# A change to a kernel

A Trainium2 kernel in Tile. Each change is traced through the code before it is run; then its result is given, and at the end why.

## The inputs

From the reference program:

~~~python
D_MODEL = 1024
BATCH = 1
SEQ = 1024
DEPTH = 1
DA_HEADS = 8
DA_HEAD_DIM = 64
DA_V_DIM = 2 * DA_HEAD_DIM
DA_QK_WIDTH = 2 * DA_HEADS * DA_HEAD_DIM
DA_WIDTH = DA_HEADS * DA_V_DIM
GLA_HEADS = 4
GLA_K_DIM = 128
GLA_V_DIM = 256
GLA_QK_WIDTH = GLA_HEADS * GLA_K_DIM
GLA_WIDTH = GLA_HEADS * GLA_V_DIM
GLA_GATE_RANK = 16
GLA_GATE_NORMALIZER = 16.0
GLA_CHUNK = 64
MIX_WIDTH = DA_WIDTH + GLA_WIDTH
Q_BLOCK = 128
NORM_EPS = 1e-6
IN_SPLITS = (DA_QK_WIDTH, DA_QK_WIDTH, DA_WIDTH, DA_WIDTH,
             GLA_QK_WIDTH, GLA_QK_WIDTH, GLA_WIDTH, GLA_WIDTH, GLA_GATE_RANK)
IN_WIDTH = sum(IN_SPLITS)
kernel_name = "hymba_diffattn_gla_sandwich"
_drawn_inputs = setup_inputs
def setup_inputs(seed: int = 0) -> dict:
    key = jax.random.key(seed)
    ks = jax.random.split(key, 14)
    f32 = jnp.float32
    L = DEPTH
    return {
        "x": jax.random.normal(ks[0], (BATCH, SEQ, D_MODEL), f32),
        "pre_norm_g": 1.0 + 0.02 * jax.random.normal(ks[1], (L, D_MODEL), f32),
        "post_norm_g": 1.0 + 0.02 * jax.random.normal(ks[2], (L, D_MODEL), f32),
        "w_in": jax.random.normal(ks[3], (L, D_MODEL, IN_WIDTH), f32) * D_MODEL ** -0.5,
        "w_gk_up": jax.random.normal(ks[4], (L, GLA_GATE_RANK, GLA_QK_WIDTH), f32) * GLA_GATE_RANK ** -0.5,
        "b_gk": 0.01 * jax.random.normal(ks[5], (L, GLA_QK_WIDTH), f32),
        "lambda_q1": 0.1 * jax.random.normal(ks[6], (L, DA_HEAD_DIM), f32),
        "lambda_k1": 0.1 * jax.random.normal(ks[7], (L, DA_HEAD_DIM), f32),
        "lambda_q2": 0.1 * jax.random.normal(ks[8], (L, DA_HEAD_DIM), f32),
        "lambda_k2": 0.1 * jax.random.normal(ks[9], (L, DA_HEAD_DIM), f32),
        "attn_subln_g": 1.0 + 0.02 * jax.random.normal(ks[10], (L, DA_V_DIM), f32),
        "gla_norm_g": 1.0 + 0.02 * jax.random.normal(ks[11], (L, GLA_V_DIM), f32),
        "w_out": jax.random.normal(ks[12], (L, MIX_WIDTH, D_MODEL), f32) * MIX_WIDTH ** -0.5,
    }
def setup_inputs(seed=0):
    import zlib
    import numpy as np
    out = dict(_drawn_inputs(seed))
    spreads = {}
    factors = {'post_norm_g': 3.944,
     'b_gk': 8.0,
     'lambda_q1': 4.685,
     'lambda_k2': 8.0,
     'attn_subln_g': 5.6,
     'gla_norm_g': 5.111}
    for name, (base, spread) in spreads.items():
        noise = np.random.default_rng([zlib.crc32(name.encode()), seed]).standard_normal(out[name].shape)
        drawn = base * np.exp(spread * noise) if base else spread * noise
        out[name] = __import__('jax').numpy.asarray(drawn.astype(out[name].dtype))
    for name, factor in factors.items():
        out[name] = (out[name] * factor).astype(out[name].dtype)
    return out
~~~

## The kernel

This version passes the check below. Parts that the changes do not touch are left out, as marked.

~~~python
from contextlib import ExitStack
import concourse.bass as bass
import concourse.tile as tile
from concourse import mybir
from concourse.masks import make_identity
from concourse._compat import with_exitstack
F32 = mybir.dt.float32
F32R = mybir.dt.float32r
AF = mybir.ActivationFunctionType
ALU = mybir.AluOpType
PSUM = bass.MemoryType.PSUM
P = 128
S = 1024
D = 1024
NT = S // P
KT = D // P
HB = 4
DA_HEADS = 8
GLA_HEADS = 4
EPS = 1e-6
BIG = 1e30
LAM_INIT = 0.2
QA, KA, VA, GA, QB, KB, VB, GB, GKL = 0, 1024, 2048, 3072, 4096, 4608, 5120, 6144, 7168
GK_RANK = 16
QSCALE = 128.0 ** -0.5
# ... lines 26 to 43 left out
):
    nc = tc.nc
    act, dve, pool, pe, sp = nc.scalar, nc.vector, nc.gpsimd, nc.tensor, nc.sync
    def fp(t):
        return t.bitcast(F32)
    def cols(half):
        return slice(half * 512, half * 512 + 512)
    const = ctx.enter_context(tc.tile_pool(name="const", bufs=1))
    pre_g = const.tile([P, KT], F32, name="pre_g")
    ident = const.tile([P, P], F32, name="ident")
    make_identity(nc, ident)
    eps_t = const.tile([P, 1], F32, name="eps_t")
    pool.memset(eps_t, EPS)
    ones = const.tile([P, P], F32R, name="ones")
    pool.memset(fp(ones), 1.0)
    NZ = 512
    maskt = const.tile([P, NZ + P], F32, name="maskt")
# ... lines 61 to 65 left out
    dsteps = [const.tile([P, NT], F32, name=f"dstep{g}") for g in range(GLA_HEADS)]
    bgk = const.tile([P, GLA_HEADS], F32, name="bgk")
    sub_g = const.tile([P, 1], F32, name="sub_g")
    gla_g = const.tile([P, 2], F32, name="gla_g")
    lam = const.tile([P, 1], F32, name="lam")
    lams = const.tile([P, 2], F32, name="lams")
# ... lines 72 to 74 left out
    }
    v_d = [tc.dram_tile([2, P, NT, P], F32, name=f"v{h}_d") for h in range(DA_HEADS)]
    g_d = [tc.dram_tile([P, S], F32, name=f"g{h}_d") for h in range(DA_HEADS)]
    gq_d = [tc.dram_tile([3, P, S], F32, name=f"gq{g}_d") for g in range(GLA_HEADS)]
    gv_d = [tc.dram_tile([2, P, NT, P], F32, name=f"gv{g}_d") for g in range(GLA_HEADS)]
# ... lines 80 to 85 left out
    psum = ctx.enter_context(tc.tile_pool(name="psum", bufs=1, space=PSUM))
    def bank(i, shape, name):
        return psum.tile(shape, F32, tag=f"b{i}", name=name)
    free = list(range(8))
    def take_bank(shape, name):
        i = free.pop(0)
        return bank(i, shape, name), i
    def mm(*a, **k):
        tc.keep_in_program_order(pe.matmul(*a, **k))
    def tr(dst, src):
        tc.keep_in_program_order(pe.transpose(dst, src, ident))
    edge = ctx.enter_context(tc.tile_pool(name="edge", bufs=1, side="right"))
    pool.memset(edge.tile([P, 120], F32, name="edge"), 0.0)
    hw = ctx.enter_context(tc.tile_pool(name="hw", bufs=1, side="right", reuse_waits="tile"))
    hpool_cm = tc.tile_pool(name="hpool", bufs=1, side="right")
    hpool = hpool_cm.__enter__()
    H = {}
    def block(n):
        if n not in H:
            pool_h, pieces = (hpool, 1) if n in ("s3", "s4") else (hw, 2)
            H[n] = [
                [
                    pool_h.tile(
# ... lines 109 to 115 left out
    def at(part, j):
        per = HB // len(part)
        return part[j // per][:, j % per]
    for n in ("h11", "h12"):
        block(n)
    kp = ctx.enter_context(tc.tile_pool(name="kp", bufs=1))
    ap_cm = tc.tile_pool(name="ap", bufs=1)
    ap = ap_cm.__enter__()
    def t2k(tag, bufs, name, dt=F32, shape=(P, 512)):
        return ap.tile(list(shape), dt, tag=tag, name=name, bufs=bufs)
    def t_c(name):
        return t2k("c", 4, name)
    def t_st(name, dt=F32):
        return t2k("st", 4, name, dt)
# ... lines 130 to 138 left out
    def load_raw(p):
        if p < len(pairs) and p not in raws:
            c0 = pairs[p][2]
            raws[p] = []
            for kh in range(2):
                r = ap.tile([P, HB, 256], F32, tag="raw", name="w_raw", bufs=4)
                rows = slice(kh * 512, kh * 512 + 512)
                sp.dma_start(r, w_in[0, rows, c0 : c0 + 256].rearrange("(k p) c -> p k c", p=P))
                raws[p].append(r)
    EARLY = 5
# ... lines 149 to 160 left out
    LEAD = 8
    ws, early = {}, {}
    def load_early(p):
        c0 = pairs[p][2]
        r = kp.tile([P, 2, HB, P], F32, tag=f"ks{p % 2}", name="w_early")
        for kh in range(2):
            rows = slice(kh * 512, kh * 512 + 512)
            sp.dma_start(r[:, kh], w_in[0, rows, c0 : c0 + P].rearrange("(k p) c -> p k c", p=P))
        early[p] = r
    def prepare(i):
        if i >= len(order) or i in ws:
            return
        if i < 4:
            act_ins, dve_ins = normed[0]
            with tc.issue_after(act_ins.ins), tc.issue_after(dve_ins.ins):
                make_weights(i)
        else:
            make_weights(i)
    def make_weights(i):
# ... lines 180 to 197 left out
        w = ap.tile([P, 2, HB, P], F32R, tag="ring", name="w", bufs=NRING)
# ... lines 199 to 201 left out
    LEFT = {1: "h11", 2: "h12", 3: "s4", 4: "h22", 5: "s1", 6: "s2", 7: "s3"}
    NRING = 5
    def multiply(i, ps, start):
        hi, lo = H[LEFT[order[i][1]]]
        w = ws.pop(i)
        for j, (a, b) in enumerate(((0, hi), (1, hi), (0, lo))):
            for k in range(HB):
                mm(
                    ps, w[:, a, k, :], at(b, k),
                    start=(start and j == 0 and k == 0), stop=(j == 2 and k == HB - 1),
                    skip_group_check=not start,
                )
    later = []
    def after(steps, fn):
        later.append([steps, fn])
    def tick():
        for item in list(later):
            item[0] -= 1
            if item[0] <= 0:
                later.remove(item)
                item[1]()
    def turned(c, sink):
        def go():
            pt, i = take_bank([P, 4, P], "vtr")
            for j in range(4):
                tr(pt[:, j, :], c[:, j * P : (j + 1) * P])
            sink(pt)
            free.append(i)
        after(3 if made[0] < 16 else 2, go)
    decs = {}
    def take(kind, n, half, unit, c):
        cs = cols(half)
        if kind in ("QA", "KA"):
            h = n + unit
            ending = made[0] > len(order) - LEAD
            tag, bufs = ("raw", 4) if ending and order[made[0] - 1][1] == 7 else ("st", 2)
            st = ap.tile([P, 2, 512], F32R, tag=tag, name="qk_st", bufs=bufs)
# ... lines 239 to 242 left out
            for m in range(2):
                rows = slice(64 * m, 64 * m + 64)
                ins = sp.dma_start(d[m, :, :, cs].rearrange("t p s -> p t s"), fp(st[rows]))
                if ending:
                    tc.keep_in_program_order(ins)
        elif kind == "VA":
            def sink(pt):
                st = ap.tile([P, 2, 4, P], F32R, tag="st", name="v_st", bufs=2)
                act.copy(st[:, 0], pt)
                dve.tensor_tensor(st[:, 1], pt, fp(st[:, 0]), ALU.subtract)
                for t in range(2):
                    sp.dma_start(v_d[n + unit][t, :, half * 4 : half * 4 + 4, :], fp(st[:, t]))
            turned(c, sink)
        elif kind == "VB":
            def sink(pt):
                st = ap.tile([P, 4, P], F32, tag="st", name="gv_st", bufs=2)
                act.copy(st, pt)
                sp.dma_start(gv_d[n][unit, :, half * 4 : half * 4 + 4, :], st)
            turned(c, sink)
        elif kind in ("GA", "GB"):
            g = ap.tile([P, 512], F32, tag="st", name="g_st", bufs=2)
            act.activation(g, c, AF.Exp, scale=-1.0)
            act.activation(g, g, AF.Ln, bias=1.0)
            act.activation(g, g, AF.Exp, scale=-1.0)
            dve.tensor_tensor(g, c, g, ALU.mult)
            d = g_d[n + unit] if kind == "GA" else gg_d[n][unit]
            sp.dma_start(d[:, cs], g)
        elif kind == "QB":
            g = n + unit
            e_q, _ = decs[g]
            q = ap.tile([P, 2, 512], F32, tag="st", name="gq_st", bufs=2)
            dve.scalar_tensor_tensor(q[:, 0], c, QSCALE, e_q[:, cs], ALU.mult, ALU.mult)
            dve.tensor_tensor(
                q[:, 1].rearrange("p (n i) -> p n i", i=P),
                q[:, 0].rearrange("p (n i) -> p n i", i=P),
                dsteps[g][:, half * 4 : half * 4 + 4].unsqueeze(2).to_broadcast([P, 4, P]),
                ALU.mult,
            )
            sp.dma_start(gq_d[g][0:2, :, cs].rearrange("t p s -> p t s"), q)
        else:
            g = n + unit
            k = ap.tile([P, 512], F32, tag="st", name="gk_st", bufs=2)
            dve.tensor_tensor(k, c, decs[g][1][:, cs], ALU.mult)
            sp.dma_start(gq_d[g][2, :, cs], k)
    sums = {}
    def step(i):
        p, n = order[i]
        kind, m, _ = pairs[p]
        def snap(k, ps):
            b[k] = t_c("s") if k == "s3" and p >= len(pairs) - 2 else t2k("s", 2, "s")
            act.copy(b[k], ps)
        b = sums.setdefault(p, {})
        name = {1: "x", 2: "y", 5: "z", 6: "x", 4: "y", 7: "x", 3: "z"}[n]
        if n in (1, 2, 4, 5):
            b[name], b["i" + name] = take_bank([P, 512], name)
        ps = b[name]
        multiply(i, ps, n not in (6, 7, 3))
        def done(half, unit, p0, p1):
            c = t_c("c")
            dve.tensor_tensor(c, p0, p1, ALU.add)
            take(kind, m, half, unit, c)
        if n == 1:
            snap("s1", ps)
        elif n == 2:
            done(0, 0, ps, b["s1"])
            free.append(b["iy"])
        elif n == 6:
            snap("s2", ps)
        elif n == 7:
            snap("s3", ps)
            free.append(b["ix"])
            done(1, 1, b["z"], b["s3"])
            done(1, 0, b["y"], b["s3"])
            free.append(b["iy"])
        elif n == 3:
            done(0, 1, ps, b["s2"])
            free.append(b["iz"])
        tick()
    dec_n = [0]
    def t_dec(name):
        dec_n[0] += 1
        return kp.tile([P, S], F32, tag=("k0", "k1", "q0", "q1")[dec_n[0] % 4], name=name)
    xs, x2 = [], []
    def load_x(st):
        if st < 4:
            if st % 2 == 0:
                tag = ("s3_hi0", "s3_lo0")[st // 2]
                x2.append(hpool.tile([P, 2, D], F32, tag=tag, name="x2"))
            xt = x2[-1][:, st % 2, :]
        else:
            xt = t_dec("xt")
        sp.dma_start(xt, x[0, st * P : (st + 1) * P, :])
        xs.append(xt)
    def scale_x(st, cs):
        x_cs = xs[st][:, cs]
        pool.tensor_scalar(x_cs, x_cs, norms[st], 1.0, ALU.mult, ALU.mult)
    norms, normed = {}, []
    def norm_x(*sts):
        n = len(sts)
        ssq = const.tile([P, 4, n], F32, tag=f"ssq{sts[0]}", name="ssq", bufs=1)
        for i, st in enumerate(sts):
            junk = hw.tile([P, D], F32, tag=("s2_hi0", "s2_lo0")[st % 2], name="junk")
            ins = act.activation(
                junk, xs[st], AF.Square, scale=D**-0.5, accum_out=ssq[:, 0, i : i + 1]
            )
            if n == 1:
                tc.keep_in_program_order(ins)
        normed[:] = [rstd(nc, ssq[:, :, :n], eps_t, tc.keep_in_program_order if n == 1 else None)]
        for i, st in enumerate(sts):
            norms[st] = ssq[:, 1, i : i + 1]
            if n == 1:
                scale_x(st, cols(0))
            else:
                scale_x(st, slice(0, D))
    for st in range(4):
        load_x(st)
    sp.dma_start(pre_g, pre_norm_g[0].rearrange("(k p) -> p k", p=P))
    load_raw(0)
    for st in range(4, 8):
        load_x(st)
    load_raw(1)
    load_early(2)
    load_early(3)
    load_early(4)
    for st in range(4):
        norm_x(st)
    for st in range(4):
        scale_x(st, cols(1))
    def put(ps, k, dst, j):
        hi, lo = dst
        act.activation(at(hi, j), ps, AF.Copy, scale=pre_g[:, k : k + 1])
        dve.scalar_tensor_tensor(
            at(lo, j), ps, pre_g[:, k : k + 1], fp(at(hi, j)), ALU.mult, ALU.subtract
        )
    f1 = [hpool.tile([P, HB, 512], F32, tag=f"s4_{n}0", name=f"f1{n}") for n in ("hi", "lo")]
    def first(h):
        ps = [take_bank([P, 512], "xT") for _ in range(HB)]
        for i in range(4):
            for j in range(HB):
                k = h * HB + j
                tr(ps[j][0][:, i * P : (i + 1) * P], xs[i][:, k * P : (k + 1) * P])
        hi, lo = H[("h11", "h12")[h]]
        for j in range(HB):
            put(ps[j][0], h * HB + j, (hi, lo), j)
            if h:
                act.activation(f1[h][:, j], ps[j][0], AF.Copy, scale=pre_g[:, h * HB + j : h * HB + j + 1])
            else:
                pool.tensor_tensor(f1[h][:, j], fp(at(hi, j)), fp(at(lo, j)), ALU.add)
            free.append(ps[j][1])
    def parts(n, j, f):
        hi, lo = block(n)
        act.copy(at(hi, j), f)
        dve.tensor_tensor(at(lo, j), f, fp(at(hi, j)), ALU.subtract)
    def blocks(j):
        pss = []
        for k in (j, j + HB):
            ps, i = take_bank([P, 512], "xT")
            for n in range(4):
                tr(ps[:, n * P : (n + 1) * P], xs[4 + n][:, k * P : (k + 1) * P])
            pss.append(ps)
            free.append(i)
        k = j + HB
        h21 = t_c("h21")
        act.activation(h21, pss[0], AF.Copy, scale=pre_g[:, j : j + 1])
        put(pss[1], k, block("h22"), j)
        s1 = t_c("s1")
        dve.scalar_tensor_tensor(s1, pss[1], pre_g[:, k : k + 1], h21, ALU.mult, ALU.add)
        parts("s1", j, s1)
        h11 = f1[0][:, j]
        dve.tensor_tensor(h21, h11, h21, ALU.subtract)
        dve.tensor_tensor(h11, s1, h11, ALU.subtract)
        parts("s2", j, h11)
        parts("s3", j, h21)
    made = [0]
    fill = []
    def wo_raw(i):
        return ap.tile([P, 512], F32, tag=f"wo{i}", name="wo_raw", bufs=1)
    def t_wx(name):
        return t2k("wx", 2, name, F32R)
    def two(t):
        return t.rearrange("p (i c) -> p i c", i=2)
    kept = tc.keep_in_program_order
    def wo_prep():
        for j in range(HB):
            for q in range(2):
                raw = [two(wo_raw(i)) for i in range(2)]
                for i in range(2):
                    r0 = D + (2 * j + i) * P
                    src = w_out[0, r0 : r0 + P, :].rearrange("p (d q c) -> p d q c", d=2, q=2)
                    sp.dma_start(raw[i], src[:, :, q, :])
                (b11, b12), (b21, b22) = [[r[:, d] for d in range(2)] for r in raw]
                def split(n, src):
                    x = two(t_wx("wo_x"))
                    kept(act.copy(x[:, 0], src))
                    kept(dve.tensor_tensor(x[:, 1], src, fp(x[:, 0]), ALU.subtract))
                    dst = woe[n][:, :, j, q * 256 : q * 256 + 256].rearrange("t p c -> p t c")
                    sp.dma_start(dst, fp(x))
                def less(a, b):
                    pool.tensor_tensor(b, a, b, ALU.subtract)
                yield
                yield
                yield
                split(1, b11)
                less(b12, b11)
                yield
                split(5, b11)
                split(3, b22)
                less(b22, b12)
                yield
                split(7, b12)
                split(2, b21)
                less(b22, b11)
                yield
                split(6, b11)
                less(b21, b11)
                yield
                split(4, b11)
                yield
        for e in range(D // P):
            raw = [wo_raw(dh) for dh in range(2)]
            for dh in range(2):
                sp.dma_start(raw[dh], w_out[0, e * P : (e + 1) * P, cols(dh)])
            yield
            yield
            yield
            for dh in range(2):
                hi = t_wx("wo_hi")
                kept(act.copy(hi, raw[dh]))
                lo = raw[dh].bitcast(F32R)
                kept(dve.tensor_tensor(lo, raw[dh], fp(hi), ALU.subtract))
                for t, src in enumerate((hi, lo)):
                    sp.dma_start(wod[e][t][:, cols(dh)], fp(src))
                yield
    wo_steps = wo_prep()
    def go(n):
        for _ in range(n):
            i = made[0]
            if i == len(order):
                return
            made[0] = i + 1
            for a in range(4):
                prepare(i + a)
            step(i)
            if order[i][0] > EARLY and order[i][1] not in (2, 7):
                next(wo_steps, None)
            if fill and next(fill[0], 0) == 0:
                fill.pop(0)
    prepare(0)
    first(0)
    for i in range(1, 4):
        prepare(i)
    go(1)
    first(1)
    norm_x(4, 5)
    norm_x(6, 7)
    go(2)
    for j in range(HB):
        blocks(j)
        go(1)
    go(3)
    s4 = [kp.tile([P, 2, 512], F32, tag=f"k{i}", name="s4") for i in range(2)]
    for j in range(HB):
        dve.tensor_tensor(s4[j // 2][:, j % 2], f1[1][:, j], f1[0][:, j], ALU.subtract)
    for j in range(HB):
        parts("s4", j, s4[j // 2][:, j % 2])
    gkl = kp.tile([P, S], F32R, tag="ks0", name="gkl")
    ku = kp.tile([P, 2, 512], F32R, tag="ks1", name="ku")
    up, keep = ku[:, 0], fp(ku)[:, 1]
    def low_rank():
        R = GK_RANK
        pool.memset(keep, 1.0)
        pool.memset(keep.rearrange("p (c i) -> p c i", i=64)[:, :, 0:1], 0.0)
        gk_up = t_c("gk_up")[:R]
        sp.dma_start(gk_up, w_gk_up[0])
        wl2 = kp.tile([P, KT + HB, 64], F32R, tag="q0", name="wl2")
# ... lines 518 to 532 left out
        for half in range(2):
            cs = cols(half)
            ps, i = take_bank([P, 512], "gkl_ps")
            terms = ((0, "h11"), (HB, "h12")) if half == 0 else ((0, "s1"), (KT, "h22"))
# ... lines 537 to 553 left out
    def decay(g):
        b, t = t_dec("b"), t_dec("t")
        for half in range(2):
            cs = cols(half)
            ps, i = take_bank([P, 512], "gk")
            mm(ps, up[:, g * P : (g + 1) * P], gkl[:, cs], start=True, stop=True)
# ... lines 560 to 565 left out
        for half in range(2):
            cs = cols(half)
            dve.tensor_tensor_scan(b[:, cs], keep, t[:, cs], 0.0, ALU.mult, ALU.add)
        b4 = b.rearrange("p (n c i) -> p n c i", c=2, i=64)
        dstep = dsteps[g]
        last = const.tile([P, NT, 2], F32, tag="last", name="last", bufs=2)
# ... lines 572 to 606 left out
    def mean_square(os, tile):
        sq = tile("sq")
        act.activation(sq, os[0], AF.Square)
        for o in os[1:]:
            sq2 = tile("sq")
            act.activation(sq2, o, AF.Square)
            dve.tensor_tensor(sq, sq, sq2, ALU.add)
        return sq
    loaded = {}
    def gla_loads(g, half):
        if g < GLA_HEADS and (g, half) not in loaded:
            cs = cols(half)
            kq = kp.tile([P, 2, 512], F32, tag="q0", name="kq")
            v = kp.tile([P, 2, 4, P], F32, tag="k0", name="gv")
            qd = kp.tile([P, 512], F32, tag="q1", name="gqd")
# ... lines 622 to 628 left out
    def gla(g):
        u = None
        for half in range(2):
            cs = cols(half)
            kq, v, qd = gla_loads(g, half)
            gates = kp.tile([P, 2, 512], F32, tag="ks1", name="gg")
            yield
            o = kp.tile([P, 2, 512], F32, tag="ks0", name="go")
            an = kp.tile([P, 2, 4, P], F32, tag="k1", name="gan")
# ... lines 638 to 656 left out
            for m in range(2):
# ... lines 658 to 666 left out
                for i in range(min(2, NT - 1 - n)):
                    u1, u = u, ap.tile([P, 256], F32, tag="gu", name="gu", bufs=3)
# ... lines 669 to 693 left out
            hl = kp.tile([P, 2, 512], F32R, tag="k1", name="sq_hl")
# ... lines 695 to 713 left out
            def four(t):
                return t.rearrange("p t (i s c) -> p (t i) s c", i=2, c=P)
            def pair_of(t):
                return t.rearrange("p (i s c) -> p i s c", i=2, c=P)
            g4, xa, xb = four(gates), pair_of(t_wx("m_xa")), pair_of(t_wx("m_xb"))
            xc = pair_of(t_c("m_xc"))
            s1, s2, s4, hi_s1 = xa[:, 0], xa[:, 1], xb[:, 0], xb[:, 1]
            pool.tensor_tensor(fp(s1), h21, h22, ALU.add)
            pool.tensor_tensor(fp(s2), fp(s1), h11, ALU.subtract)
            pool.tensor_tensor(h21, h11, h21, ALU.subtract)
            pool.tensor_tensor(fp(s4), h12, fp(s2), ALU.subtract)
            yield
            for n, src, hi in (
                (4, h22, g4[:, 0]), (7, h21, g4[:, 1]), (1, h11, g4[:, 2]), (5, s1, hi_s1),
                (6, s2, xc[:, 0]), (2, h12, g4[:, 3]), (3, s4, xc[:, 1]),
            ):
                raw, hi, lo = src.bitcast(F32), hi.bitcast(F32R), src.bitcast(F32R)
                act.copy(hi, raw)
                dve.tensor_tensor(lo, raw, fp(hi), ALU.subtract)
                for i, part in enumerate((hi, lo)):
                    sp.dma_start(
                        mixe[n][half * 2 : half * 2 + 2, :, i, g, :].rearrange("s p c -> p s c"),
                        fp(part),
                    )
            yield
    def chain(*streams):
        for st in streams:
            yield from st
    def load_qk(h, n, half):
        if h % 2 and half == 0 and n != "q":
            t = smps[0].tile([P, 2, 512], F32R, tag=f"{n}0", name=f"{n}0")
        else:
            t = kp.tile([P, 2, 512], F32R, tag=f"{n}{half}", name=f"{n}{half}")
        for m in range(2):
            d = qk_d["q" if n == "q" else "k"][h][m, :, :, cols(half)]
            if n != "ks":
                sp.dma_start(fp(t[:, m]), d.rearrange("t p s -> (t p) s"))
            else:
                for i in range(2):
                    sp.dma_start(fp(t[64 * i : 64 * i + 64, m]), d[1 - i])
        qk[h, n, half] = t
    qk, smps = {}, []
    go(order.index((11, 5)) - made[0])
    fill.append(chain(*(gla(g) for g in range(GLA_HEADS))))
    go(len(order) - made[0] - LEAD)
    for _ in fill[0] if fill else ():
        pass
    fill.clear()
    for n in ("q", "k", "ks"):
        load_qk(0, n, 1)
        if n != "q":
            load_qk(0, n, 0)
    load_qk(0, "q", 0)
    E, wo = D // P, {}
    md = mixd.rearrange("(e p) s -> p e s", p=P)
    HOME = {1: "h11", 6: "h12", 7: "s1", 2: "h11", 5: "h12", 4: "s1", 3: "h11"}
    blocks_b = {}
    def weights(n, i, order_kept=False):
        for t, part in enumerate(("hi", "lo")):
            tile = hw.tile([P, 2, 512], F32R, tag=f"{HOME[n]}_{part}{i}", name=f"wo_{part}")
            ins = sp.dma_start(fp(tile), woe[n][t][:, 2 * i : 2 * i + 2, :])
            if order_kept:
                tc.keep_in_program_order(ins)
            blocks_b.setdefault(n, {})[t, i] = tile
    def plain_weights(e):
        wo[e] = [
            hw.tile(
                [P, D], F32R, tag=f"{('h22', 'h11', 'h12', 's1')[e // 2]}_{n}{e % 2}", name=f"wo_{n}"
            )
            for n in ("hi", "lo")
        ]
        for t in range(2):
            tc.keep_in_program_order(sp.dma_start(fp(wo[e][t]), wod[e][t]))
    n_mix = [0]
    def mix_tiles():
        n_mix[0] += 1
        return [
            hw.tile([P, 8, P], F32R, tag=f"s2_{n}{n_mix[0] % 2}", name=f"m_{n}")
            for n in ("hi", "lo")
        ]
    order_o = [(n, i) for n in (1, 6, 7, 2, 5, 4, 3) for i in range(HB)]
    mixes = []
    def mix(order_kept=False):
        k = len(mixes)
        if k < len(order_o):
            n, i = order_o[k]
            tag = f"s2_{('hi', 'lo')[k % 2]}{k // 2 % 2}"
            t = hw.tile([P, 2, HB, P], F32R, tag=tag, name="m_piece")
            ins = sp.dma_start(fp(t), mixe[n][i])
            if order_kept:
                tc.keep_in_program_order(ins)
            mixes.append(t)
    for n in (1, 6):
        for i in range(2):
            weights(n, i)
    go(2)
    mix(True)
    mix(True)
    go(3)
    go(3)
    for _ in range(4):
        tick()
    ap_cm.__exit__(None, None, None)
    hpool_cm.__exit__(None, None, None)
    order_b = list(free)
    assert len(order_b) == 8
    SC, TR, PO, Y = order_b[:3], order_b[3:5], order_b[5], order_b[6:]
    def merge(*streams):
        now = [st[0] for st in streams]
        live = [iter(st[3]) for st in streams]
        until = [None] * len(streams)
        while any(live):
            ready = [i for i, it in enumerate(live) if it and (until[i] is None or until[i]())]
            i = min(ready, key=lambda i: now[i])
            now[i] = max(now[i], min(now[k] for k in ready))
            c = next(live[i], None)
            until[i] = None
            if c is None:
                live[i] = None
            elif callable(c):
                until[i] = c
            else:
                begin, end, cost, _ = streams[i]
                now[i] += c * (end - begin) / cost
    smp_cm = tc.tile_pool(name="sm", bufs=1, reuse_waits="tile")
    smp = smp_cm.__enter__()
    smps.append(smp)
    pp = ctx.enter_context(tc.tile_pool(name="pp", bufs=1, side="right", reuse_waits="tile"))
    stored, last_mix = [], {}
    def parts_of(n):
        return [(0, max(n, 256))] if n <= 512 else [(0, 512), (512, max(n, 768))]
    def load_v(h):
        v = [smp.tile([P, NT, P], F32R, tag=f"v{t}", name=f"v{t}", bufs=2) for t in range(2)]
        for t in range(2):
            sp.dma_start(fp(v[t]), v_d[h][t])
        return v
    n_sc, n_tr = [0], [0]
    def sc_bank(name, shape):
        n_sc[0] += 1
        return bank(SC[n_sc[0] % 3], shape, name)
    def tr_bank(name, shape):
        n_tr[0] += 1
        return bank(TR[n_tr[0] % 2], shape, name)
    w, used, scored = {}, set(), []
    def scores(h, qb):
        n = (qb + 1) * P
        qc = slice(qb % 4 * P, qb % 4 * P + P)
        st = const.tile([P, 6], F32, tag="stt", name="stt", bufs=4)
        p0 = pp.tile([P, n], F32, tag=f"p0_{qb}", name="p0", bufs=1)
        p1 = smp.tile([P, S], F32, tag="p1", name="p1", bufs=2)
        for m, p in enumerate((p0, p1)):
            q = qk[h, "q", qb // 4][:, m, qc]
            parts = parts_of(n)
            for i, (a, b) in enumerate(parts):
                sc = sc_bank("sc", [P, 512])
                for j, name in enumerate(("k", "ks")):
                    for half in range(2):
                        lo, hi = max(a, half * 512), min(b, half * 512 + 512)
                        if lo < hi:
                            mm(
                                sc[:, lo - a : hi - a], q,
                                qk[h, name, half][:, m, lo - half * 512 : hi - half * 512],
                                start=(j == 0), stop=(j == 1),
                            )
                e = min(b, n)
                last = i == len(parts) - 1
                dve.tensor_tensor_reduce(
                    p[:, a:e], sc[:, : e - a],
                    maskt[:, NZ + P - (e - a) :] if last else maskt[:, : e - a],
                    1.0, 3e38 if i == 0 else st[:, 4 + m : 5 + m], ALU.add, ALU.min,
                    st[:, m : m + 1] if last else st[:, 4 + m : 5 + m],
                )
                c = 0.08 + (e - a) / 512 * 0.56
                if last:
                    act.activation(
                        p[:, :n], p[:, :n], AF.Exp, bias=st[:, m : m + 1], scale=-1.0,
                        accum_out=st[:, 2 + m : 3 + m],
                    )
                if last and m:
                    dve.reciprocal(st[:, 4:6], st[:, 2:4])
                    pool.tensor_scalar(
                        p1[:, :n], p1[:, :n], st[:, 5:6], lam, ALU.mult, ALU.mult
                    )
                    dve.scalar_tensor_tensor(
                        p0[:, :n], p0[:, :n], st[:, 4:5], p1[:, :n], ALU.mult, ALU.subtract
                    )
                    w[h, qb] = p0
                    c += 0.25 + n / 1024 * 1.4
                yield c
    def all_scores():
        for h in range(DA_HEADS):
            for qb in range(NT - 1, -1, -1):
                if qb % 2 and h:
                    yield lambda h=h, qb=qb: (h - 1, qb // 2) in used
                yield from scores(h, qb)
                if qb == 4 and h + 1 < DA_HEADS:
                    for n in ("q", "k", "ks"):
                        load_qk(h + 1, n, 1)
                    for n in ("k", "ks"):
                        load_qk(h + 1, n, 0)
            if h + 1 < DA_HEADS:
                load_qk(h + 1, "q", 0)
        scored.append(True)
    def values(h, j, v, o):
        yield lambda: (h, 2 * j) in w
        po = bank(PO, [P, 256], "po")
        def turn(g):
            n = 512 if g < j else 384
            pt = tr_bank("wtr", [P, 512])
            for c in range(0, n, P):
                t, i = (c // 256, c % 256 // P) if c < 256 or g < j else (1, 1)
                kt = 2 * g + t
                tr(pt[:, c : c + P], w[h, 2 * j + i][:, kt * P : (kt + 1) * P])
            hi = smp.tile([P, 512], F32R, tag="wt_hi", name="wt_hi", bufs=3)
            lo = smp.tile([P, 512], F32R, tag="wt_lo", name="wt_lo", bufs=3)
            act.copy(hi[:, :n], pt[:, :n])
            dve.tensor_tensor(lo[:, :n], pt[:, :n], fp(hi[:, :n]), ALU.subtract)
            return hi, lo
        def times(g, wt):
            hi, lo = wt
            for t in range(2):
                kt = 2 * g + t
                end = kt == 2 * j + 1
                ns = 256 if not end else P
                for i, (a, b) in enumerate(((v[0], hi), (v[1], hi), (v[0], lo))):
                    mm(
                        po[:, 256 - ns :], a[:, kt, :], b[:, 256 * t : 256 * t + ns],
                        start=(kt == 0 and i == 0), stop=(kt >= 2 * j and i == 2),
                        skip_group_check=end,
                    )
        ready = []
        for g in range(j + 1):
            ready.append((g, turn(g)))
            if g == j:
                used.add((h, j))
            yield 0.5
            if len(ready) > 1:
                times(*ready.pop(0))
                yield 0.5
        if j == 0:
            yield 0.5
        times(*ready.pop(0))
        act.copy(o[:, j % 2 * 256 : j % 2 * 256 + 256], po)
        yield 0.5
    def attn_norm(h, half, o):
        if h < DA_HEADS - 1:
            gate = smp.tile([P, 512], F32, tag="gate", name="gate", bufs=2)
        else:
            gate = kp.tile([P, 512], F32, tag=("q1", "k1")[half], name="gate")
        sp.dma_start(gate, g_d[h][:, cols(half)])
        sq = smp.tile([P, 512], F32, tag="r", name="sq", bufs=1)
        act.activation(sq, o, AF.Square)
        hl = smp.tile([P, 2, 512], F32R, tag="sq_hl", name="sq_hl", bufs=1)
        act.copy(hl[:, 0], sq)
        dve.tensor_tensor(hl[:, 1], sq, fp(hl[:, 0]), ALU.subtract)
        yield 0.0
        yield 0.0
        n_tr[0] += 1
        ms = bank(TR[n_tr[0] % 2], [P, 512], "ms")
        for i in range(2):
            mm(ms, ones, hl[:, i], start=(i == 0), stop=(i == 1))
        r = smp.tile([P, 512], F32, tag="r", name="r", bufs=1)
        act.activation(r, ms, AF.Ln, bias=eps_t, scale=1.0 / P)
        act.activation(r, r, AF.Exp, scale=-0.5)
        dve.scalar_tensor_tensor(r, o, sub_g, r, ALU.mult, ALU.mult)
        pool.tensor_tensor(gate, r, gate, ALU.mult)
        if h < DA_HEADS - 1:
            sp.dma_start(mixd[h * P : (h + 1) * P, cols(half)], gate)
            stored.append(h)
        else:
            last_mix[half] = gate
        yield 0.0
    def mingle(a, b):
        a, b = iter(a), iter(b)
        for c in a:
            yield c
            if callable(c):
                continue
            c = next(b, None)
            if c is not None:
                yield c
        yield from b
    def all_values():
        carry = iter(())
        nxt = load_v(0)
        for h in range(DA_HEADS):
            v = nxt
            o = [smp.tile([P, 512], F32, tag="o", name="o", bufs=3) for _ in range(2)]
            yield from mingle(values(h, 3, v, o[1]), carry)
            if h + 1 < DA_HEADS:
                nxt = load_v(h + 1)
            yield from values(h, 2, v, o[1])
            yield from mingle(
                chain(values(h, 1, v, o[0]), values(h, 0, v, o[0])), attn_norm(h, 1, o[1])
            )
            carry = attn_norm(h, 0, o[0])
        yield next(carry)
        yield lambda: (ENDS[2], 0) in ps_d
        early_ends()
        yield from carry
    wop = ctx.enter_context(tc.tile_pool(name="wop", bufs=1, side="right", reuse_waits="tile"))
    def pin(first, ins):
        if first:
            tc.keep_in_program_order(ins)
    def load_mix(st, e, n, pool_d=None):
        rows = slice(st * P, (st + 1) * P)
        if pool_d:
            raw = pool_d.tile([P, 4, P], F32, tag="m_raw", name="m_raw", bufs=4)
        else:
            raw = wop.tile([P, 4, P], F32, tag="m_raw", name="m_raw", bufs=4)
        sp.dma_start(raw[:, :n, :], md[:, e : e + n, rows])
        return raw
    def mix_part(st, e, n, raw=None, pool_d=None):
        raw = load_mix(st, e, n, pool_d) if raw is None else raw
        if pool_d:
            hi, lo = (
                pool_d.tile([P, 4, P], F32R, tag=f"m_{p}", name=f"m_{p}", bufs=4) for p in ("hi", "lo")
            )
        else:
            hi, lo = mix_tiles()
        pin(pool_d, act.copy(hi[:, :n, :], raw[:, :n, :]))
        dve.tensor_tensor(lo[:, :n, :], raw[:, :n, :], fp(hi[:, :n, :]), ALU.subtract)
        return hi, lo
    def last_part(st, part):
        src = last_mix[st // 4][:, st % 4 * P : st % 4 * P + P]
        hi, lo = part
        pin(True, act.copy(hi[:, 3, :], src))
        dve.tensor_tensor(lo[:, 3, :], src, fp(hi[:, 3, :]), ALU.subtract)
    def times(ps, part, e0, dh, e, last):
        mh, ml = part
        hi, lo = wo[e]
        for i, (a, b) in enumerate(((mh, hi), (ml, hi), (mh, lo))):
            mm(
                ps, a[:, e - e0, :], b[:, cols(dh)],
                start=(e == e0 and i == 0), stop=(e == last and i == 2),
            )
    def y_bank(st, dh, name):
        return bank(Y[dh], [P, 512], name)
    def y_tile():
        return smp.tile([P, 512], F32, tag="yst", name="yst", bufs=4)
    def out_early():
        xs_left = ENDS[: NT - 2]
        to_load = [(n, t) for n in (7, 2, 5, 4, 3) for t in range(2)]
        sums = {
            n: [
                hw.tile([P, 2, 512], F32, tag=f"h22_{part}{i}", name="y_sum") for i in range(2)
            ]
            for n, part in ((1, "hi"), (6, "lo"))
        }
        mix()
        for k, (n, i) in enumerate(order_o):
            mix()
            if k % 2 == 0 and k > 1 and to_load:
                weights(*to_load.pop(0), True)
            elif k in (17, 19, 21, 23):
                plain_weights((k - 17) // 2)
            if k % 4 == 3 and xs_left:
                rows = slice(xs_left[0] * P, xs_left.pop(0) * P + P)
                sp.dma_start(out[0, rows, :], x[0, rows, :])
            ps = y_bank(0, k % 2, "ypart")
            block_n, piece = blocks_b[n], mixes[k]
            for j in range(HB):
                for p, (a, b) in enumerate(((0, 0), (1, 0), (0, 1))):
                    mm(
                        ps, piece[:, a, j, :], block_n[b, j // 2][:, j % 2],
                        start=(j == 0 and p == 0), stop=(j == HB - 1 and p == 2),
                    )
                yield 0.93
            even, odd = yd[2 * i], yd[2 * i + 1]
            y = sums[n][i // 2][:, i % 2] if n in sums else y_tile()
            if n in (6, 7):
                dve.tensor_tensor(y, ps, sums[{6: 1, 7: 6}[n]][i // 2][:, i % 2], ALU.add)
            else:
                act.copy(y, ps)
            if n in (1, 6, 7):
                for d in {1: even[:1], 6: even[1:], 7: odd}[n]:
                    sp.dma_start(d, y)
            else:
                for d in {2: even[:1], 3: even[1:], 4: odd[:1], 5: (odd[1], even[1])}[n]:
                    pool.dma_start(d, y, accum_op=ALU.add)
# ... lines 1094 to 1114 left out
        for n, st in enumerate(ENDS[:2]):
            if n:
                yield lambda: scored
            for dh in range(2):
                yp = smp.tile([P, 512], F32, tag="yst", name="yp", bufs=4)
# ... lines 1120 to 1122 left out
        for st in ENDS[:2]:
# ... lines 1124 to 1127 left out
            if st == ENDS[0]:
                mix_pair(2)
                yp = smp.tile([P, 512], F32, tag="yst", name="yp", bufs=4)
                sp.dma_start(yp, yd[ENDS[2]][0])
                seed(ENDS[2], 0, SC[2], yp)
    def mix_pair(n):
        hi, lo = (t.rearrange("p (a b) c -> p a b c", b=4) for t in mix_tiles())
        for i, st in enumerate(ENDS[n : n + 2]):
            raw = load_mix(st, 4, 3)
            act.copy(hi[:, i, :3], raw[:, :3])
            dve.tensor_tensor(lo[:, i, :3], raw[:, :3], fp(hi[:, i, :3]), ALU.subtract)
            parts_d[st] = hi[:, i], lo[:, i]
    def early_ends():
        for e in range(4, 7):
            last_times(ENDS[2], 0, parts_d[ENDS[2]], e)
        for st in ENDS[:2]:
            last_part(st, parts_d[st])
            for dh in range(2):
                last_times(st, dh, parts_d[st], 7)
        open_bank(PO)
    parts_d, ps_d = {}, {}
    opened = dict.fromkeys(Y)
    LAST, ENDS = 2, [4, 5, 6, 7, 0, 1, 2, 3]
    def open_bank(b):
        if b not in opened:
            opened[b] = bank(b, [P, 512], "yps")
            mm(opened[b], ones, wo[4][0][:, :512], start=True, stop=True)
    def seed(st, dh, b, yp):
        open_bank(b)
        ps = ps_d[st, dh] = opened.pop(b, None) or bank(b, [P, 512], "yps")
        opened[b] = None
        pin(b not in Y, act.copy(ps, yp))
    def last_times(st, dh, part, e):
        mh, ml = part
        hi, lo = wo[e]
        for i, (a, b) in enumerate(((mh, hi), (ml, hi), (mh, lo))):
            mm(
                ps_d[st, dh], a[:, e - 4, :], b[:, cols(dh)],
                start=False, stop=(e == 7 and i == 2), skip_group_check=True,
            )
    T = 8 * 36.0
    LAG = 21.0
# ... lines 1170 to 1179 left out
    fin = ctx.enter_context(tc.tile_pool(name="fin", bufs=3, reuse_waits="tile"))
    post_g = fin.tile([P, D], F32, name="post_g", bufs=1)
# ... lines 1182 to 1184 left out
    def fetch(n):
# ... lines 1186 to 1190 left out
        if n > 1:
            yps[n] = [fin.tile([P, 512], F32, name="yp", bufs=6) for _ in range(2)]
            for dh in range(int(n == 2), 2):
                sp.dma_start(yps[n][dh], yd[st][dh])
        if n >= NT - LAST:
            xts[n] = fin.tile([P, D], F32, name="xt", bufs=2)
            sp.dma_start(xts[n], x[0, st * P : st * P + P, :])
    def prime(n):
        if n < 2 or n >= NT:
            return
        st = ENDS[n]
        if n > 3:
            parts_d[st] = mix_part(st, 4, 3, raws_d[n], fin)
        last_part(st, parts_d[st])
        for dh in range(int(n == 2), 2):
            seed(st, dh, banks[(2 * n + dh) % 8], yps[n][dh])
    def finish(n):
        st = ENDS[n]
        rows = slice(st * P, (st + 1) * P)
        y = fin.tile([P, D], F32, name="y")
        ssq = const.tile([P, 4, 1], F32, tag="end_ssq", name="ssq", bufs=3)
        for dh in range(2):
            for e in range((8, 8, 7 - 3 * dh)[n] if n < 3 else 4, 8):
                last_times(st, dh, parts_d[st], e)
            junk = fin.tile([P, 512], F32, name="junk", bufs=2)
            pin(True, act.activation(
                junk, ps_d[st, dh], AF.Square, scale=D**-0.5, accum_out=ssq[:, 2 + dh]
            ))
            if n >= NT - LAST and not dh:
                dve.tensor_tensor(y[:, cols(0)], ps_d[st, 0], post_g[:, cols(0)], ALU.mult)
        total = dve.tensor_tensor(ssq[:, 0], ssq[:, 2], ssq[:, 3], ALU.add)
        if n >= NT - LAST:
            with tc.issue_after(total.ins):
                dve.tensor_tensor(y[:, cols(1)], ps_d[st, 1], post_g[:, cols(1)], ALU.mult)
        rstd(nc, ssq, eps_t)
        for dh in range(2):
            cs = cols(dh)
            if n < NT - LAST:
                dve.scalar_tensor_tensor(
# ... lines 1230 to 1239 left out
    for n in range(NT):
        prime(n + 2)
        fetch(n + 4)
        finish(n)
def rstd(nc, t, eps_t, pin=None):
    pin = pin or (lambda ins: ins)
    pin(nc.scalar.activation(t[:, 1], t[:, 0], AF.Ln, bias=eps_t))
    exp = pin(nc.scalar.activation(t[:, 1], t[:, 1], AF.Exp, scale=-0.5))
    pin(nc.vector.tensor_tensor(t[:, 2], t[:, 1], t[:, 1], ALU.mult))
    pin(nc.vector.scalar_tensor_tensor(t[:, 2], t[:, 0], EPS, t[:, 2], ALU.add, ALU.mult))
    pin(nc.vector.tensor_scalar(t[:, 2], t[:, 2], -0.5, 1.5, ALU.mult, ALU.add))
    return exp, pin(nc.vector.tensor_tensor(t[:, 1], t[:, 1], t[:, 2], ALU.mult))
_INS = [
    "x", "pre_norm_g", "post_norm_g", "w_in", "w_gk_up", "b_gk", "lambda_q1", "lambda_k1",
    "lambda_q2", "lambda_k2", "attn_subln_g", "gla_norm_g", "w_out",
]
_TC = {"schedule_with_timeline_sim": True}
_OUTS = [((1, 1024, 1024), "float32")]
def kernel(**inputs):
# ... lines 1259 to 1265 left out
    for name in _INS:
        a = _np.ascontiguousarray(inputs[name])
        arrays[f"in_{name}_dram"] = a
        args.append(nc.dram_tensor(f"in_{name}_dram", a.shape, _mybir.dt.from_np(a.dtype), kind="ExternalInput").ap())
    for i, (shape, dtype) in enumerate(_OUTS):
        dt = _mybir.dt.from_np(_np.dtype(dtype))
        args.append(nc.dram_tensor(f"out_{i}_dram", shape, dt, kind="ExternalOutput").ap())
# ... lines 1273 to 1278 left out
~~~

## The check

Each version is built for the chip and then run in the instruction-level simulator with its race detector on. The run must end, and the outputs must be finite and agree with the reference within bounds. A version can fail by a data race, a semaphore race, a deadlock, NaN or inf, wrong values, a read of memory that it has not written, or a refusal by the build. The simulator fills memory that was never written with NaN and refuses most reads of bytes that still belong to an earlier tile. Tile gives a tile its slot at its first write; tiles of one tag take their slots in the order in which the code first writes them, while other ready work may be reordered; a deadlock over slots is found when the kernel is built. The race detector takes semaphore waits and drains, with what follows from them, as order. Queue order serves between TensorE's matmuls and transposes, except in the row-tile case below; on another engine it does not order a compute instruction's write after an earlier compute instruction's read, whatever the distance. It also counts as data races, when nothing orders them, two engines on one PSUM bank and 32-partition quadrant, reads included; two matmuls from different row tiles of one tiling mode into one bank and quadrant; and two Pool instructions in which different Q7 cores both read or both write the same 16 partitions, the cores being counted from each operand's start partition. A wait on an engine's compute instruction covers its earlier compute instructions. Most reads of SBUF or PSUM bytes last written under another tensor's name are refused, padding included.

## Change 1, to the kernel above

~~~diff
--- before.py
+++ after.py
@@ -845,7 +845,9 @@
     def load_v(h):
         v = [smp.tile([P, NT, P], F32R, tag=f"v{t}", name=f"v{t}", bufs=2) for t in range(2)]
         for t in range(2):
-            sp.dma_start(fp(v[t]), v_d[h][t])
+            ins = sp.dma_start(fp(v[t]), v_d[h][t])
+            if h:
+                tc.keep_in_program_order(ins)
         return v
     n_sc, n_tr = [0], [0]
     def sc_bank(name, shape):
@@ -960,7 +962,7 @@
             gate = smp.tile([P, 512], F32, tag="gate", name="gate", bufs=2)
         else:
             gate = kp.tile([P, 512], F32, tag=("q1", "k1")[half], name="gate")
-        sp.dma_start(gate, g_d[h][:, cols(half)])
+        tc.keep_in_program_order(sp.dma_start(gate, g_d[h][:, cols(half)]))
         sq = smp.tile([P, 512], F32, tag="r", name="sq", bufs=1)
         act.activation(sq, o, AF.Square)
         hl = smp.tile([P, 2, 512], F32R, tag="sq_hl", name="sq_hl", bufs=1)
~~~

### Trace

1. Hunk 1, `load_v`: the two v loads get `tc.keep_in_program_order` for h = 1..7; h = 0 stays free. Tags v0 and v1 in `smp`, bufs=2, source `v_d[h][t]`. Hunk 2, `attn_norm`: the gate load is pinned for every head and half. Tag gate in `smp`, bufs=2, or `kp` tags k1 and q1 for head 7; source `g_d[h]`. No shape, tile, bank or access pattern changes.

2. Is the wrapped value legal? The kernel already writes `ins = sp.dma_start(...)` then `tc.keep_in_program_order(ins)` in `weights` and `mix`, and `tc.keep_in_program_order(sp.dma_start(fp(wo[e][t]), wod[e][t]))` in `plain_weights`. `if h:` tests a Python int, so it resolves while the code is traced. The call form is right.

3. Which pinned SP loads now interleave? From `out_early`: `weights(*to_load.pop(0), True)` and `plain_weights`. Before it came the `take` stores with `ending` and the two `mix(True)`. The new ones are v loads and gates, in the order in which `merge` emits them. The pin can hang if a pinned load needs a slot whose last reader is emitted later, so each slot is traced.

4. v slots: `nxt = load_v(0)` takes slot 0 of v0 and v1. Head 0: after `values(0, 3)`, `load_v(1)` takes slot 1. Head 1: after `values(1, 3)`, `load_v(2)` needs slot 0, v of head 0, whose last readers are the `times` matmuls of `values(0, 0)`, already emitted inside head 0's mingle. Middle, head 4: `load_v(5)` replaces v of head 3, whose `values(3, 0)` is complete. Last: `load_v(7)` in head 6 replaces head 5's. Every release is earlier in the emitted order.

5. Gate slots: `attn_norm(0, 1)` takes slot 0 and is drained inside head 0's mingle. `attn_norm(0, 0)` starts as carry in `values(1, 3)` and takes slot 1. `attn_norm(1, 1)` needs slot 0; its last reader is the `mixd` store of head 0 half 1, emitted before. `attn_norm(1, 0)` needs slot 1, whose carry ended inside the first mingle of head 1. The same holds through head 6. That store is free on SP, and depends on `pool.tensor_tensor(gate, r, gate, ALU.mult)`, which is earlier as well.

6. Head 7: `attn_norm(7, 1)` writes tag k1, `attn_norm(7, 0)` writes q1. Does a later score read those bytes? k half 1 and q half 1 are used for qb 7..4 only (qb 3 has n = 512, and `qb // 4` is 0). `values(7, 1)` yields `(h, 2 * j) in w`, that is (7, 2); `all_scores` goes downward, so qb 7..4 are emitted before `w[7, 2]` exists. But mingle takes one item of `a` before `b`, and that first item is the callable, which is passed without advancing `b`; so the gate comes after the condition held. Even apart from that, no `load_qk` for head 8 exists. Both tags are free in emitted order.

7. Could the other pinned stream close a cycle? `weights(2, i, True)` reuses h11 tiles of n=1, read by matmuls of k = 0..3. The first pop is at k = 2: piece 0 of n = 2 replaces hi0 and lo0 of n = 1 while k = 2 and 3 still have to be read with j // 2 = 0. Here `to_load` starts with (7, t), whose home is s1, so h11 is first replaced at the third pop, k = 6, after k = 3. n=5 replaces h12 from the fifth pop, k = 10; n=6 ends at k = 7. n=4 replaces s1 at k = 14 and 16, after n=7 ends at k = 11. n=3 replaces h11 at k = 18 and 20, after n=2 ends at k = 15. `plain_weights` at 17 uses h22; its sums are read by n = 6 and 7, done. At 19 it takes h11_0 and h11_1, while n=3 wants them at k = 18.

8. Correction to the last sentence: `plain_weights(e)` uses home index e // 2, so e = 0 and 1 (k = 17, 19) use h22 and e = 2, 3 (k = 21, 23) use h11 with parity slots 0 and 1. The pop at k = 20 is (3, 1), the tenth and last; n=3 is read at k = 24..27. Is e = 2 then waiting on later readers?

9. The count: pops at k = 2, 4, ..., 20 empty the list, so n=3 sits in h11 from 18 and 20. Tag h11_hi0 is in `hw` with default bufs=1, and `plain_weights(2)` writes it at k = 21. A load needing a slot must wait for n=3's matmuls at k = 24..27, emitted later. An SP load pinned after k = 21 can wait behind it. New are v and gate loads there. Do matmuls of k = 24 need them?10. Order of groups: n=4 is k = 20..23 and n=3 is k = 24..27. All of these read `block_n[b, 0]`, so h11_hi0 and h11_lo0 are released only by the k = 27 matmuls. Without the change nothing the PE needs up to k = 27 was pinned on SP behind that load: `mix()` has `order_kept=False`, and `weights` is exhausted. The free v and gate loads could pass it.

11. With the change, a v load emitted between k = 21 and k = 27 can stand behind `plain_weights(2)`. That window is about 24 yields of 0.93, 22 cost units before the scale, while a head lasts about `T / 8` = 36. The scale's arguments are left out; if `out_early` spans most of the T = 288, its 28 groups (104 units) stretch and the window exceeds a head. Then `values(h + 1, 3)` matmuls read the new v and, through `mm`, precede k = 27 on the PE. Cycle: v load, after h11 load, after k = 27 matmuls, after values matmuls, after v load.

12. Gates give a second cycle: a held gate holds the last read of tag r (bufs=1), so the next `sq`, `hl` and pinned `ms` matmul stall. Two norms occur per head, so this needs a shorter window.

13. Data order stays intact: no wait is removed, so neither race nor wrong values show first. The forecast is a deadlock over slots found at the build, certain once a v load, or a gate with a following norm, falls inside the window; only the unprinted stream spans leave doubt.

Verdict before the run: it deadlocks (chance of passing: 12 in 100).

### Result

The version deadlocked.

~~~text
DeadlockException: Deadlock detected!
Tile k0_8989 (needed by I-8990, InstDMACopy from kernel.py::750) is waiting for a slot of tag 'k0' (without tag= or offset=, a tile's tag is its name) of pool 'kp' (bufs=1); all of that tag's slots are held by k0_8026.
Tile ks0_8992 (needed by I-8993, InstDMACopy from kernel.py::753) is waiting for a slot of tag 'ks0' (without tag= or offset=, a tile's tag is its name) of pool 'kp' (bufs=1); all of that tag's slots are held by ks0_8029.
Tile wo_hi_8251 (needed by I-8253, InstDMACopy from kernel.py::786) is waiting for a slot of tag 'h11_hi0' of pool 'hw' (bufs=1); all of that tag's slots are held by wo_hi_7933.
Tile q0_8669 (needed by I-8670, InstDMACopy from kernel.py::750) is waiting for a slot of tag 'q0' (without tag= or offset=, a tile's tag is its name) of pool 'kp' (bufs=1); all of that tag's slots are held by q0_8198.
Tile k0_9498 (needed by I-9499, InstDMACopy from kernel.py::750) is waiting for a slot of tag 'k0' (without tag= or offset=, a tile's tag is its name) of pool 'sm' (bufs=1); all of that tag's slots are held by k0_8510.
Tile ks0_9501 (needed by I-9502, InstDMACopy from kernel.py::753) is waiting for a slot of tag 'ks0' (without tag= or offset=, a tile's tag is its name) of pool 'sm' (bufs=1); all of that tag's slots are held by ks0_8513.
Tile wo_hi_8416 (needed by I-8418, InstDMACopy from kernel.py::786) is waiting for a slot of tag 'h11_hi1' of pool 'hw' (bufs=1); all of that tag's slots are held by wo_hi_8142.
Tile sq_8476 (needed by I-8477, InstActivation from kernel.py::967) is waiting for a slot of tag 'r' of pool 'sm' (bufs=1); all of that tag's slots are held by r_8366.
Tile q1_8978 (needed by I-8979, InstDMACopy from kernel.py::750) is waiting for a slot of tag 'q1' (without tag= or offset=, a tile's tag is its name) of pool 'kp' (bufs=1); all of that tag's slots are held by q1_8499.
[cut]
~~~

## Trying a fix

Steps 9, 10 and 12 found it: `wo_hi_8251`, line 786, is `plain_weights(2)` waiting on h11_hi0, held by n=3's `wo_hi_7933`; `sq_8476` waits on `r_8366`, whose gate is behind that load. `wo_hi_8416` repeats this for `plain_weights(3)`. The message is cut; both loads must follow k = 27.

~~~diff
--- before.py
+++ after.py
@@ -1068,5 +1068,5 @@
             if k % 2 == 0 and k > 1 and to_load:
                 weights(*to_load.pop(0), True)
-            elif k in (17, 19, 21, 23):
+            elif k in (17, 19):
                 plain_weights((k - 17) // 2)
             if k % 4 == 3 and xs_left:
@@ -1082,4 +1082,7 @@
                     )
                 yield 0.93
+            if k == len(order_o) - 1:
+                plain_weights(2)
+                plain_weights(3)
             even, odd = yd[2 * i], yd[2 * i + 1]
             y = sums[n][i // 2][:, i % 2] if n in sums else y_tile()
~~~

The h11 loads are now emitted after the k = 27 matmuls that free their slots, so a pinned v or gate load behind them waits only on earlier code. All new pins stay, and no tile or slot count changes. The first use of `wo[2]` is likely in the left-out lines after the loop. What remains is a later pinned load, likely of e = 4 to 7 in those lines, with a similar inversion; their h12 and s1 readers end by k = 23. Chance of passing: 85 in 100.

The patched version passed the check.

The pass confirms that the v and gate pins can stay once `plain_weights(2)` and `plain_weights(3)` follow the k = 27 matmuls; the patched version was not run on a chip. The patch cures the fault by moving the two loads in the kept order. They could not have run during groups 21 to 26 before either, since n=3's tiles hold the h11 slots until matmuls of k = 27. "must follow k = 27" is too strong: leaving the v and gate loads unpinned, as before the change, also avoids the circle. The first use of `wo[2]` and the place of the loads of e = 4 to 7 were guesses at left-out lines.

## Why change 1 failed

The rule, from the code and the message: in one queue's kept order, a pinned load must not stand behind another pinned load whose slot is freed only by work that needs the one behind. Before the change the gate and v loads were free on SP, so they could pass the waiting `plain_weights` loads, and the pinned matmuls that free the slots could go on.

On a chip. The build stops while the instructions are being ordered, so no program exists and nothing reaches a chip.

The trace in hindsight. The cause was found. Steps 8 to 10 decided it, and step 12 names the circle that the message shows through tag `r`; step 11's v circle is not in the visible message.

Step 7 says "piece 0 of n = 2 replaces hi0 and lo0 of n = 1"; the first pop is (7, 0), home s1. It also says "At 19 it takes h11_0 and h11_1"; k = 19 is e = 1, h22 slot 1. The trace corrects both.

Step 11's window length rested on left-out spans. The stall on tag `r` shows that a gate fell inside: `r_8366` holds its slot, so it was written, and its last reader, the multiply by `gate`, still waits for the gate load.

Step 13 calls the deadlock certain once a v load falls inside the window. That is too broad: by step 11's own circle, the values matmuls that read the new v must also be emitted before those of k = 27.

To carry over. When a load is added to a queue's kept program order, list the loads before it, pinned or free, that wait for a slot, find the last reader that frees that slot, and check that this reader does not depend on the added load, also through the slots of another tag and the pinned matmuls. If the added load itself waits for a slot, check the pinned loads after it in the same way.
